# A change to a kernel

A Trainium2 kernel in raw Bass. Each change is traced through the code before it is run; then its result is given, and at the end why.

## The inputs

From the reference program:

~~~python
D_MODEL = 2048
BATCH = 1
SEQ = 256
DEPTH = 1
DEC_BATCH = 8
DEC_SEQ = 8
PAST_LEN = 2048
PAGE_SIZE = 128
LRU_WIDTH = D_MODEL // 2
LRU_BLOCKS = 16
LRU_BLOCK = LRU_WIDTH // LRU_BLOCKS
LRU_C = 8.0
CONV_WIDTH = 4
DN_HEAD_DIM = 128
DN_HEADS = (D_MODEL // 2) // DN_HEAD_DIM
DN_DK = DN_HEAD_DIM
DN_DV = DN_HEAD_DIM
DN_QK = DN_HEADS * DN_DK
DN_VW = DN_HEADS * DN_DV
DN_CHUNK = 64
POOL_WIDTH = D_MODEL // 2
POOL_WINDOWS = (2, 4, 8, 16)
POOL_GROUPS = 4
POOL_GROUP = POOL_WIDTH // POOL_GROUPS
POOL_BUF = 15
D_FF = 4 * D_MODEL
EPS = 1e-6
IN_SPLITS = (LRU_WIDTH, LRU_WIDTH, DN_QK, DN_QK, DN_VW, DN_VW, DN_HEADS, DN_HEADS, POOL_WIDTH, D_MODEL, D_MODEL, D_MODEL)
D_IN = sum(IN_SPLITS)
kernel_name = 'hybrid_rglru_deltanet_pool_step'
~~~

The reference program's inputs, by name, type and shape:

~~~text
x_prompt: float32 [1, 256, 2048]
x_sample: float32 [8, 8, 2048]
state_lru_h: float32 [1, 8, 1024]
state_lru_conv: float32 [1, 8, 3, 1024]
state_dn_s: float32 [1, 8, 8, 128, 128]
state_dn_conv: float32 [1, 8, 3, 3072]
state_pool: float32 [1, 8, 15, 1024]
norm_mix: float32 [1, 2048]
w_in: float32 [1, 2048, 13328]
lru_conv_w: float32 [1, 4, 1024]
lru_conv_b: float32 [1, 1024]
lru_gate_a_w: float32 [1, 16, 64, 64]
lru_gate_a_b: float32 [1, 1024]
lru_gate_x_w: float32 [1, 16, 64, 64]
lru_gate_x_b: float32 [1, 1024]
lru_lambda: float32 [1, 1024]
dn_conv_w: float32 [1, 4, 3072]
dn_a_log: float32 [1, 8]
dn_dt_bias: float32 [1, 8]
dn_norm_w: float32 [1, 128]
pool_w: float32 [1, 4, 256, 256]
pool_scale: float32 [1, 1024]
w_br_lru: float32 [1, 1024, 2048]
w_br_dn: float32 [1, 1024, 2048]
w_br_pool: float32 [1, 1024, 2048]
w_out: float32 [1, 2048, 2048]
norm_mlp: float32 [1, 2048]
w_up: float32 [1, 2048, 8192]
w_down: float32 [1, 8192, 2048]
norm_final: float32 [2048]
~~~

## The kernel

This version passes the check below. Parts that the changes do not touch are left out, as marked.

~~~python
from contextlib import ExitStack
import numpy as np
import concourse.bass as bass
from concourse import mybir
ALU = mybir.AluOpType
ACT = mybir.ActivationFunctionType
F32 = mybir.dt.float32
F32R = mybir.dt.float32r
P = 128
D = 2048
NP, DB, DT = 256, 8, 8
NS = DB * DT
N = NP + NS
# ... lines 14 to 28 left out
C_MIX, C_MLP, C_FIN, C_CW = 0, KD, 2 * KD, 3 * KD
# ... lines 30 to 46 left out
class Chain:
    def __init__(self, eng, sem):
        self.eng, self.sem, self.n, self.loop = eng, sem, 0, None
    def link(self, ins):
        ins.then_inc(self.sem, 1)
        self.n += 1
        if self.loop is None:
            self.eng.wait_ge(self.sem, self.n)
        else:
            it, start, first, per = self.loop
            self.eng.wait_ge(self.sem, it * per + (self.n - first * per))
# ... lines 58 to 64 left out
def cols(t, index, width, lo=0, n=None, rows=P):
    n = width if n is None else n
    if isinstance(index, int):
        return t[0:rows, index * width + lo:index * width + lo + n]
    return t[0:rows, bass.ds(index * width + lo, n)]
def build(nc, A):
    with ExitStack() as ctx:
# ... lines 72 to 77 left out
        RAW, HI = sb("raw", RING * TILE), sb("hi", RING * TILE, F32R)
        LO = nc.alloc_sbuf_tensor_at("lo", [P, RING * TILE], F32R, offset=at_raw)
# ... lines 80 to 91 left out
        PRM = sb("params", NPAR)
        R = sb("rms_scale", N)
        GS = sb("gate", 2 * N)
        RN, BG = sb("qk_scale_rows", N), sb("beta_gamma_rows", N)
        RS, SELS = sb("rows_split", 2 * N, F32R), sb("row_pickers", 2 * P, F32R)
        COL = sb("token_columns", 3 * 56)
# ... lines 98 to 103 left out
        SELW = sb("sample_tokens", P)
# ... lines 105 to 111 left out
        def samples_of(t, lo):
            return t.rearrange("p (b x) -> p b x", b=DB)[:, :, lo:lo + DT]
        def scr(lo, n, rows=P):
            return SCR[0:rows, lo:lo + n]
        CI, CO, PAD = scr(0, CT * 24), scr(768, CT * 27), [scr(1632, 347), scr(1984, 347)]
        CV, TR, TI, TH, G2, GL, AA = (scr(2336 + 2 * N * i, 2 * N) for i in range(7))
        GWT = scr(2336 + 14 * N, 4 * P)
        SEG = scr(2336 + 14 * N + 4 * P, N, 16)
        FM = QKV[:, 18 * N:18 * N + 6 * P]
        ROW = [SCR[0:16, 2976 + N * i:2976 + N * (i + 1)] for i in (0, 1, 2, 3, 6, 7, 8, 9, 10, 11)]
        SQ8, SQA = MG[:, 0:8 * N], MG[:, 0:2 * N]
        GQ = (G2, G2, G2, MG[:, 14 * N:16 * N])
        HR = nc.alloc_sbuf_tensor_at("head_rows", [P, 2 * N], F32R, offset=at_qkv + 4 * 24 * N)
        RM = [HR[:, 0:N], HR[:, N:2 * N]]
# ... lines 126 to 136 stand in the diff
        XTC, XXC, YYC = W0[:, 0:3 * CB], U12[:, 0:3 * CB], YY[:, 0:3 * CB]
        assert o + 22 * P == 24 * N
        UP = scr(0, 910)
        SA, SB_ = scr(910, 910), scr(1820, 910)
        DD = scr(2730, 2 * N)
        PW = scr(3370, GROUPS * 2 * GW_)
        PI, PO = scr(5418, KW * DB * PB), scr(6378, KW * (DB + 1) * PB)
        ZT, O1 = scr(0, 2 * N), scr(2 * N, 2 * N)
        RO = scr(4 * N, N, 16)
        ZR = nc.alloc_sbuf_tensor_at("z_rows", [P, 2 * N], F32R, offset=at_qkv + 4 * 29 * N)
        ZRM = [ZR[:, 0:N], ZR[:, N:2 * N]]
        OSQ = scr(7 * N, 8 * N)
        OV, OT = scr(7 * N, N, 16), scr(8 * N, N, 16)
        RT = [scr(15 * N, N), scr(16 * N, N)]
        HF = scr(0, 2 * N)
        TF = scr(15 * N, 4 * 4)
        T0, T1, T2 = RT[0], RT[1], scr(17 * N, N)
        SQB, TOK = QKV[:, 16 * N:18 * N], scr(18 * N, 5 * 4)
        tokens = ((P, 0), (P, P), (NS, 2 * P))
        MB = [ctx.enter_context(nc.psum_tensor(f"main{i}", [P, 512], F32)) for i in range(4)]
        AX = [ctx.enter_context(nc.psum_tensor(f"aux{i}", [P, 512], F32)) for i in range(4)]
        def sem(name):
            return ctx.enter_context(nc.semaphore(name))
        raw_full = [sem(f"raw_full{i}") for i in range(RING)]
        hi_ready = sem("hi_ready")
        lo_ready, tile_used, evacuated = sem("lo_ready"), sem("tile_used"), sem("evacuated")
        (const_loaded, conv_in_loaded, ones_ready, masks_ready, xhi_ready, xlo_ready, sq_used, var_ready, sqrt_ready) = map(sem, (
            "const_loaded", "conv_in_loaded", "ones_ready", "masks_ready", "xhi_ready", "xlo_ready", "sq_used", "var_ready",
            "sqrt_ready"))
        x_loaded = [sem(f"x_loaded{i}") for i in range(8)]
        sqx_ready, sqx_pool, sqx_sum = sem("x_squares"), sem("x_squares_pool"), sem("x_squares_sum")
        prefix_ready, tail_copied, conv_ready, th_ready, qkv_ready = map(sem, (
            "prefix_ready", "tail_copied", "conv_ready", "th_ready", "qkv_ready"))
        (row_a, row_b, row_c, row_d, row_e, row_f, row_g, row_psum, row_cols, row_beg, qk_sq) = map(sem, (
            "row_abs", "row_exp", "row_one_plus", "row_ln", "row_decay", "row_decay_exp", "row_gamma", "row_psum",
            "row_cols", "row_exp_cols", "qk_sq"))
        (gw_loaded, gates_psum, gate_tanh, la_ready, a_ready, m_ready, root_ready, h_ready, lho_copied,
         gsq_ready, gin_ready, gth_ready) = map(sem, (
            "gw_loaded", "gates_psum", "gate_tanh", "log_a_ready", "a_ready", "one_minus_a2", "root_ready",
            "h_ready", "lho_copied", "gelu_sq", "gelu_in", "gelu_tanh"))
        of_ready, ohi_ready, o_ready = sem("of_ready"), sem("ohi_ready"), sem("o_ready")
        gate_ready, merged_ready, mhi_ready, mlo_ready = map(sem, (
# ... lines 179 to 189 stand in the diff
            "o_sq", "o_ss_psum", "o_scale_rows", "z_rows", "z_bcast", "z_tanh"))
        x2_loaded, sq2_ready, sq2_used, sq2_sum, xh2_ready, xg2_ready = map(sem, (
            "residual_loaded", "sq2_ready", "sq2_used", "sq2_sum", "xh2_ready", "xg2_ready"))
        hf_ready, hm_ready, out_ready = map(sem, ("relu2_hi", "relu2_lo", "out_ready"))
        (last_half, last_squared, last_summed, last_sums, tok_var, tok_root, tok_rms, rms_spread, gained) = map(sem, (
            "last_half", "last_squared", "last_summed", "last_sums", "token_var", "token_root", "token_rms",
            "rms_spread", "gained"))
        first_rms, first_spread, ident_ready = sem("first_rms"), sem("first_spread"), sem("ident_ready")
        out_stored, y_stored = sem("out_stored"), sem("y_stored")
        dve_step, act_step, pool_step = sem("dve_step"), sem("act_step"), sem("pool_step")
# ... lines 200 to 275 left out
        def _(pool):
# ... lines 277 to 351 left out
            ch.link(pool.tensor_copy(SELW[:, 0:NS].rearrange("p (b t) -> p b t", b=DB),
                                     ident.rearrange("p (b x) -> p b x", b=DB)[:, :, 0:DT]))
            ch.link(pool.tensor_tensor(BM[0:NS, 0:4], BM[0:NS, 0:4], BM[0:NS, 4:8], ALU.add))
# ... lines 355 to 365 left out
            def history(strip, strips_done, ct, evac):
# ... lines 367 to 369 left out
                for m in range(2):
                    ins = pool.tensor_copy(
                        PAD[m][:, NP + 3:347].rearrange("p (b t) -> p b t", b=DB)[:, :, 0:CW - 1],
                        cols(CI, ct, 24, 24 * m, 24).rearrange("p (b t) -> p b t", b=DB))
                ins.then_inc(prefix_ready, 1)
                pool.wait_ge(evacuated, evac)
                for m in range(2):
                    pool.tensor_copy(cols(CO, ct, 27, 27 * m, 3), PAD[m][:, NP:NP + 3])
                    ins = pool.tensor_copy(
                        cols(CO, ct, 27, 27 * m + 3, 24).rearrange("p (b t) -> p b t", b=DB),
# ... lines 380 to 384 left out
            def lru(it):
# ... lines 386 to 389 left out
                for m in range(2):
                    pool.tensor_copy(cols(LHO, it, 18, 9 * m, 1), TR[:, m * N + NP - 1:m * N + NP])
                    ins = pool.tensor_copy(cols(LHO, it, 18, 9 * m + 1, 8),
                                           TR[:, m * N + NP + DT - 1:(m + 1) * N:DT])
                ins.then_inc(lho_copied, 1)
            def gate_weights(it):
                pool.wait_ge(gates_psum, it)
                pool.dma_start(GWT, cols(A["gates"], it, 4 * P)).then_inc(gw_loaded, 16)
# ... lines 398 to 410 left out
            def head(h, following):
                pool.dma_start(SS.rearrange("p (b v) -> p b v", b=DB), A["s_in"][:, h].rearrange("b k v -> k b v")) \
                    .then_inc(ss_loaded, 16)
                pool.wait_ge(dt_exp, h + 1)
# ... lines 415 to 420 stand in the diff
                if following:
                    rows(h + 1).then_inc(rm_ready, 1)
                pool.wait_ge(dn_done, h + 1)
                pool.dma_start(A["s_out"][:, h].rearrange("b k v -> k b v"),
                               SS.rearrange("p (b v) -> p b v", b=DB)).then_inc(ss_stored, 16)
                pool.dma_start(A["p_out"][h], S1).then_inc(ss_stored, 16)
                if following:
                    pool.memset(XT[:, 0:NP], 0.0)
                    pool.memset(XX[:, 0:NP], 0.0).then_inc(x_cleared, 1)
                pool.wait_ge(ss_stored, h * 32 + 32)
            def clear_rows():
                pool.memset(XT, 0.0)
# ... lines 433 to 440 stand in the diff
                pool.sem_inc(rm_ready, 1)
            def half(h0):
                ch.link(pool.memset(WQS, 0.0))
                clear_rows()
                for h in range(h0, h0 + 3):
                    head(h, True)
                head(h0 + 3, False)
# ... lines 448 to 509 left out
        def walk(split, n0, per, it, tiles, after):
            for j in range(tiles):
                split(n0, per, it, j)
                for step in after.get(j + 1, ()):
                    step()
        def walk_ahead(split, n0, per, it, tiles, after):
            split(n0, per, it, 0)
            for j in range(tiles):
                if j + 1 < tiles:
                    split(n0, per, it, j + 1)
                for step in after.get(j + 1, ()):
# ... lines 521 to 524 left out
        def qkv_steps(rms, silu, rows):
# ... lines 526 to 530 left out
            for i, part in enumerate((0, 1, 6, 2, 4, 5)):
                steps.setdefault(10 + 4 * i, []).append(lambda part=part: rows(part))
            steps.setdefault(34, []).append(lambda: rows(3))
            return steps
        def down_tile(d):
# ... lines 536 to 551 stand in the diff
            return steps
        @block.scalar
        def _(act):
            ch = Chain(act, act_step)
            act.dma_start(PRM[:], A["params"]).then_inc(const_loaded, 16)
            act.dma_start(LH0[:], A["lru_h0"]).then_inc(const_loaded, 16)
            def split(n0, per, it, j):
# ... lines 559 to 562 left out
                act.activation(HI[:, slot * TILE:(slot + 1) * TILE], RAW[:, slot * TILE:(slot + 1) * TILE],
                               ACT.Copy).then_inc(hi_ready, 1)
# ... lines 565 to 570 left out
            for g in range(4):
# ... lines 572 to 574 left out
                for k in range(4 * g, 4 * g + 4):
                    if k % 2 == 0:
                        act.wait_ge(x_loaded[k // 2], 16)
                    act.activation(XH[:, k * N:(k + 1) * N], MG[:, k * N:(k + 1) * N], ACT.Copy,
                                   scale=PRM[:, C_MIX + k:C_MIX + k + 1]).then_inc(xhi_ready, 1)
# ... lines 580 to 586 left out
            def row_scalars(part):
# ... lines 588 to 594 left out
                if part == 2:
                    act.wait_ge(row_e, 1)
                    act.activation(ROW[8], ROW[7], ACT.Exp, scale=-1.0).then_inc(row_f, 1)
                    return
                if part == 3:
                    act.wait_ge(row_cols, 1)
                    for c, n in enumerate((P, P, NS)):
                        ins = act.activation(COL[0:n, c * 56 + 48:c * 56 + 56], COL[0:n, c * 56 + 8:c * 56 + 16],
# ... lines 603 to 606 left out
                act.activation(ROW[2], ROW[0], ACT.Tanh, scale=0.5)
# ... lines 608 to 620 left out
            for i, n in enumerate((28, 29, 30, 32)):
# ... lines 622 to 632 left out
            def lru_step(it, k):
                if k == 0:
                    act.wait_ge(gates_psum, it + 1)
                    for m in range(2):
                        act.activation(TR[:, m * N:(m + 1) * N], AX[2 * m][:, 0:N], ACT.Tanh, scale=0.5,
                                       bias=cols(PRM, it, 2, C_GA + m, 1))
                        ins = act.activation(TI[:, m * N:(m + 1) * N], AX[2 * m + 1][:, 0:N], ACT.Tanh, scale=0.5,
                                             bias=cols(PRM, it, 2, C_GX + m, 1))
                    ins.then_inc(gate_tanh, 1)
                elif k == 1:
# ... lines 643 to 646 left out
                elif k == 2:
                    act.wait_ge(m_ready, it + 1)
                    act.activation(TR, TH, ACT.Sqrt, scale=-1.0).then_inc(root_ready, 1)
                elif k == 3:
                    act.wait_ge(evacuated, it * 4 + (LRU_T + 4 + BANKS))
                    act.activation(GQ[it], GL, ACT.Square).then_inc(gsq_ready, 1)
                elif k == 4:
                    act.wait_ge(gin_ready, it + 1)
                    act.activation(GQ[it], GQ[it], ACT.Tanh, scale=0.7978845608028654).then_inc(gth_ready, 1)
                elif k == 5:
                    act.wait_ge(of_ready, it + 1)
                    act.activation(cols(OH, it, 2 * N), GL, ACT.Copy).then_inc(ohi_ready, 1)
                    act.wait_ge(lho_copied, it + 1)
            def lru(it, after):
                walk_ahead(split, LRU_N, 8, it, 8, after)
# ... lines 662 to 664 left out
            def gate(it, s, t0, g0):
                act.wait_ge(evacuated, it * 8 + (t0 + 4 * s + 2 + BANKS))
                act.activation(GS[:], GS[:], ACT.Tanh, scale=0.5).then_inc(gate_ready, 1)
            def dn_step(h, k):
                if k == 0:
                    act.wait_ge(bc_psum, h + 1)
                    act.wait_ge(dt_ready, h + 1)
                    act.activation(DTM, DTM, ACT.Exp).then_inc(dt_exp, 1)
                    act.activation(EG, AX[2][:, 0:N], ACT.Exp)
                    act.activation(VT, cols(QKV, h, N, V0), ACT.Copy).then_inc(vt_ready, 1)
                elif k == 1:
                    act.wait_ge(tok_psum, h + 1)
                    for c, n in enumerate((P, P, NS)):
# ... lines 678 to 699 stand in the diff
                else:
                    own = joined({8: [lambda: gate(it, 0, t0, 0)]}, dn_steps(dn_step, it + h0, False))
# ... lines 702 to 708 stand in the diff
            gated(0, GPL_N, GPL_T, 0, {4: [lambda k=k: lru_step(3, k) for k in (0, 3, 1, 4, 2)], 6: [lambda: lru_step(3, 5)]})
            for it in range(1, 4):
                gated(it, GPL_N, GPL_T, 0, late(it - 1, GPL_T, 0))
            def pool_hi(g):
                act.wait_ge(of_ready, 4 + g + 1)
                act.activation(OH[:, 2 * g * N:2 * (g + 1) * N], DD, ACT.Copy).then_inc(ohi_ready, 1)
# ... lines 715 to 718 left out
            def o_squares():
                act.wait_ge(dn_done, HEADS)
                act.activation(OSQ, QKV[:, V0:V0 + 8 * N], ACT.Square).then_inc(osq_ready, 1)
            def z_gate(s):
                act.wait_ge(evacuated, Z_T + 2 * s + 2 + BANKS)
                act.activation(ZT, GS[:], ACT.Tanh, scale=0.5).then_inc(zr_tanh, 1)
                act.wait_ge(of_ready, 8 + s + 1)
                act.activation(OH[:, 2 * s * N:2 * (s + 1) * N], O1, ACT.Copy).then_inc(ohi_ready, 1)
            walk(split, Z_N, 16, 0, 16, {**late(3, GPP_T, 4), 4: [o_squares], 6: [lambda: root(3)],
                                         8: [lambda: z_gate(0)], 12: [lambda: z_gate(1)], 16: [lambda: z_gate(2)]})
            def merged_hi(strip):
                act.wait_ge(merged_ready, strip + 1)
                act.activation(cols(MH, strip, 2 * N), cols(MG, strip, 2 * N), ACT.Copy, scale=0.5) \
                    .then_inc(mhi_ready, 1)
            def gated_dn(it, after):
                walk(split, GPD_N, 12, it, 12, {**after, 8: [lambda: gate(it, 0, GPD_T, 0)],
                                                10: [lambda: merged_hi(it * 2)]})
            def late_dn(it):
                return {2: [lambda: gate(it, 1, GPD_T, 0)], 4: [lambda: merged_hi(it * 2 + 1)]}
# ... lines 738 to 740 left out
            def residual(s):
# ... lines 742 to 744 left out
                act.activation(GS[:], cols(X2, s, 2 * N), ACT.Square).then_inc(sq2_ready, 1)
                for m in range(2):
                    ins = act.activation(cols(XH, s, 2 * N, m * N, N), cols(X2, s, 2 * N, m * N, N), ACT.Copy,
                                         scale=cols(PRM, s, 2, C_MLP + m, 1))
                ins.then_inc(xh2_ready, 1)
            def out(it, after):
                walk(split, OUT_N, 8, it, 8, {**after, 8: [lambda: residual(it * 2)]})
# ... lines 752 to 754 left out
            def relu2(it, s):
# ... lines 756 to 759 left out
                act.activation(OH[:, 2 * s * N:2 * (s + 1) * N], HF, ACT.Copy).then_inc(hf_ready, 1)
            def mlp(it, after):
                ups_ = {8 + 4 * s: [lambda s=s: relu2(it, s)] for s in range(4)}
                walk(split, MLP_N, 32, it, 32, {**ups_, **after})
            def last_squares(d):
# ... lines 765 to 767 left out
                if d < 6:
                    for c in (2 * d, 2 * d + 1):
                        ins = act.activation(MG[:, c * N:(c + 1) * N], X2[:, c * N:(c + 1) * N], ACT.Copy,
                                             scale=PRM[:, C_FIN + c:C_FIN + c + 1])
# ... lines 772 to 787 left out
        def _(dve):
# ... lines 789 to 792 left out
            def tt(out, a, b, op):
                return dve.tensor_tensor(out, a, b, op)
# ... lines 795 to 799 left out
            def split(n0, per, it, j):
# ... lines 801 to 803 left out
                tt(LO[:, t], RAW[:, t], HI[:, t].bitcast(F32), ALU.subtract).then_inc(lo_ready, 1)
# ... lines 805 to 825 left out
            for g in range(4):
                split(0, 8, 0, 2 * g)
                for k in range(4 * g, 4 * g + 4):
                    dve.wait_ge(xhi_ready, k + 1)
                    c = slice(k * N, (k + 1) * N)
                    stt(XL[:, c], MG[:, c], PRM[:, C_MIX + k:C_MIX + k + 1], XH[:, c].bitcast(F32),
                        ALU.mult, ALU.subtract).then_inc(xlo_ready, 1)
# ... lines 833 to 903 left out
            def silu(strip, part):
# ... lines 905 to 912 left out
                else:
                    dve.wait_ge(th_ready, strip + 1)
                    stt(cols(QKV, strip, 2 * N), TH, 1.0, CV, ALU.add, ALU.mult).then_inc(qkv_ready, 1)
# ... lines 916 to 999 left out
            def lru_step(it, k):
# ... lines 1001 to 1041 left out
                else:
                    dve.wait_ge(ohi_ready, it + 1)
                    tt(cols(OL, it, 2 * N), GL, cols(OH, it, 2 * N).bitcast(F32), ALU.subtract).then_inc(o_ready, 1)
# ... lines 1045 to 1056 left out
            def gate(n0, t0, it, s):
                tile_done(n0, 12, it, 6 * s + 3)
                dve.wait_ge(evacuated, it * 8 + (t0 + 4 * s + BANKS))
                for m in range(2):
                    tt(GS[:, m * N:(m + 1) * N], MB[m][:, 0:N], R[:], ALU.mult).then_inc(evacuated, 1)
            def merge(n0, t0, g0, it, s, branch):
# ... lines 1063 to 1070 left out
                dve.wait_ge(evacuated, it * 8 + (t0 + 4 * s + 4 + BANKS))
# ... lines 1072 to 1096 left out
            def dn_step(h, k):
                if k == 0:
                    dve.wait_ge(bc_psum, h + 1)
                    for c, (n, lo, hi) in enumerate(((P, 0, P), (P, P, 2 * P), (NS, NP, N))):
                        ins = ts(DTM[0:n, lo:hi], AX[2][0:n, lo:hi], cols(COL, h, 1, c * 56 + 8, 1, n),
                                 ALU.subtract, 0.0, ALU.min)
                    ins.then_inc(dt_ready, 1)
                    link(tt(KT, cols(QKV, h, N, 8 * N), AX[0][:, 0:N], ALU.mult))
                    tt(QT, cols(QKV, h, N), AX[1][:, 0:N], ALU.mult)
                    tt(KB, KT, AX[3][:, 0:N], ALU.mult).then_inc(khat_ready, 1)
                elif k == 1:
                    dve.wait_ge(tok_psum, h + 1)
                    dve.wait_ge(dtm_ready, h + 1)
                    tt(LT[:, 0:NP], AX[0][:, 0:NP], DTM[:, 0:NP], ALU.mult)
                    link(tt(LT[0:NS, NP:N], AX[1][0:NS, N:N + NS], DTM[0:NS, NP:N], ALU.mult))
                    for i in range(4):
                        ins = tt(blocks(YYC, i), diagonal(LT, i), mask(0, i), ALU.mult)
                    link(ins)
                    tt(XTC[:, 0:2 * CB].rearrange("p (u c) -> p u c", u=2), mask(5),
                       YYC[:, 0:2 * CB].rearrange("p (u c) -> p u c", u=2), ALU.subtract)
                    link(tt(XTC[0:NS, 2 * CB:3 * CB], CM[0:NS, 5 * CB:6 * CB], YYC[0:NS, 2 * CB:3 * CB], ALU.subtract))
                    dve.transpose(XXC[:, 0:2 * CB], XTC[:, 0:2 * CB])
                    dve.transpose(XXC[0:NS, 2 * CB:3 * CB], XTC[0:NS, 2 * CB:3 * CB]).then_inc(x_ready, 1)
                    for n, c in both:
                        tt(QKD[0:n, c], AX[1][0:n, c], DTM[0:n, c], ALU.mult)
                elif k < 15 and k % 2:
                    level = (k - 3) // 2
                    dve.wait_ge(y_psum, h * 6 + (level + 1))
                    if level < SMALL_LEVELS:
                        ins = tt(YYC[:, 0:2 * CB].rearrange("p (u c) -> p u c", u=2),
                                 AX[0][:, 0:2 * CB].rearrange("p (u c) -> p u c", u=2), mask(level + 1), ALU.mult)
                        if level < 2:
                            ins = tt(YYC[0:NS, 2 * CB:3 * CB], AX[0][0:NS, 2 * CB:3 * CB],
                                     CM[0:NS, (level + 1) * CB:(level + 2) * CB], ALU.mult)
# ... lines 1131 to 1136 left out
                elif k < 15:
                    level = (k - 4) // 2
                    dve.wait_ge(z_psum, h * 6 + (level + 1))
                    if level < SMALL_LEVELS - 1:
                        ins = tt(XTC[:, 0:2 * CB], XTC[:, 0:2 * CB], AX[0][:, P:P + 2 * CB], ALU.subtract)
                        c = slice(2 * CB, 3 * CB)
                        if level == 0:
                            ins = tt(XTC[0:NS, c], XTC[0:NS, c], AX[0][0:NS, P + 2 * CB:P + 3 * CB], ALU.subtract)
                        if level == 1:
                            for i in range(2):
                                r = slice(CB * i, CB * (i + 1))
                                ins = tt(XT[r, NP + CB * i:NP + CB * (i + 1)], XTC[r, c], AX[0][r, P + 2 * CB:P + 3 * CB],
                                         ALU.subtract)
                        link(ins)
                        ins = dve.transpose(XXC[:, 0:2 * CB], XTC[:, 0:2 * CB])
                        if level == 0:
                            ins = dve.transpose(XXC[0:NS, c], XTC[0:NS, c])
                        ins.then_inc(x_ready, 1)
                    elif level == SMALL_LEVELS - 1:
                        link(tt(XTC[:, 0:2 * CB], XTC[:, 0:2 * CB], AX[0][:, P:P + 2 * CB], ALU.subtract))
# ... lines 1157 to 1160 left out
                        for i in range(4):
                            dve.tensor_copy(diagonal(XT, i, 2), XTC[CB * i:CB * (i + 1), 0:2 * CB]
                                            .rearrange("p (u c) -> p u c", u=2))
                    else:
                        ins = tt(XT[:, 0:NP], XT[:, 0:NP], AX[3][:, 0:NP], ALU.subtract)
                        if level < 5:
                            link(ins)
# ... lines 1168 to 1184 stand in the diff
                    for b in range(DB):
                        t = NP + DT * b + DT - 1
                        c = slice(b * P, (b + 1) * P)
                        ins = stt(SS[:, c], SS[:, c], EG[:, t:t + 1], AX[b // 4][:, b % 4 * P:(b % 4 + 1) * P],
                                  ALU.mult, ALU.add)
# ... lines 1190 to 1196 stand in the diff
                elif h0 is not None:
                    own = joined(own, dn_steps(dn_step, it + h0, False))
# ... lines 1199 to 1208 stand in the diff
                steps[2].insert(1, gate1)
                return steps
            gated(0, GPL_N, GPL_T, 0, 0, 0, {4: [lambda k=k: lru_step(3, k) for k in (3, 0, 4, 1, 5, 2, 6)],
                                            5: [lambda: lru_step(3, 7)]})
            for it in range(1, 4):
                gated(it, GPL_N, GPL_T, 0, 0, 0, late(it - 1, GPL_N, GPL_T, 0, 0, 0))
            ups = UP.rearrange("p (m c) -> p m c", m=2)
            def pool_sums(g):
                w = 2 << g
                tile_done(POOL_N, 16, 0, 4 * g + 3)
                if g == 0:
                    dve.wait_ge(ss_stored, 4 * 32)
# ... lines 1221 to 1228 left out
                for i in range(g + 1):
                    dst = (SA, SB_)[i % 2].rearrange("p (m c) -> p m c", m=2)
                    lo, s = (2 << i) - 1, 1 << i
                    link(tt(dst[:, :, lo:455], src[:, :, lo:455], src[:, :, lo - s:455 - s], ALU.add))
# ... lines 1233 to 1235 left out
                for m in range(2):
                    tt(DD[:, m * N:m * N + 16], F16[:, 16 * m:16 * (m + 1)], ups[:, m, PB:PB + 16], ALU.subtract)
                    stt(DD[:, m * N + 16:m * N + NP], src[:, m, PB + 16:PB + NP], 1.0 / w,
                        ups[:, m, PB + 16:PB + NP], ALU.mult, ALU.subtract)
                    v3 = lambda t: t[:, m, PB + NP:455].rearrange("p (b t) -> p b t", b=DB)[:, :, PB:PB + DT]
                    ins = stt(DD[:, m * N + NP:(m + 1) * N].rearrange("p (b t) -> p b t", b=DB), v3(src), 1.0 / w,
                              v3(ups), ALU.mult, ALU.subtract)
                ins.then_inc(d_ready, 1)
            def pool_out(g):
# ... lines 1245 to 1251 left out
                tt(OL[:, c], DD, OH[:, c].bitcast(F32), ALU.subtract).then_inc(o_ready, 1)
# ... lines 1253 to 1266 left out
            def z_out(s):
# ... lines 1268 to 1280 left out
                tt(OL[:, c], O1, OH[:, c].bitcast(F32), ALU.subtract).then_inc(o_ready, 1)
# ... lines 1282 to 1286 left out
            dve.wait_ge(ss_stored, HEADS * 32)
# ... lines 1288 to 1316 left out
            def relu2(it, s):
# ... lines 1318 to 1323 left out
                tt(OL[:, c], HF, OH[:, c].bitcast(F32), ALU.subtract).then_inc(hm_ready, 1)
# ... lines 1325 to 1368 left out
        def _(pe):
# ... lines 1370 to 1374 left out
            def tile(n0, per, t0, tper, it, j, t, kb, blocks, xh, xl, wait=None, between=(), half=None):
# ... lines 1376 to 1379 left out
                for m in range(2):
                    if kb == 0:
                        pe.wait_ge(evacuated, it * tper + (t0 + t + m + 1))
# ... lines 1383 to 1438 left out
            def strip(n0, per, t0, tper, it, j, t, xh, xl, waits=None, tiles=4, between=None):
# ... lines 1440 to 1481 left out
            wide_x, wide_k, wide_v = (scr(lo, 3 * P) for lo in (5 * N + 64, 6 * N + 64, 2 * N))
# ... lines 1483 to 1487 left out
            def dn_step(h, k, first):
                def mm(out, a, b):
                    return pe.matmul(out, a, b, start=True, stop=True)
                if k == 0:
# ... lines 1492 to 1494 left out
                    if not (isinstance(h, int) and h == 0):
                        pe.wait_ge(dn_done, h)
                    lo, hi = SELS[:, 0:P], SELS[:, P:2 * P]
                    mm(AX[2][:, 0:N], hi, RM[1])
                    mm(AX[0][:, 0:N], hi, RM[0])
                    mm(AX[1][:, 0:N], lo, RM[0])
                    mm(AX[3][:, 0:N], lo, RM[1]).then_inc(bc_psum, 1)
                elif k == 1:
# ... lines 1503 to 1505 left out
                    for lo in (0, P):
                        mm(AX[0][:, lo:lo + P], KT[:, lo:lo + P], KB[:, lo:lo + P])
                        mm(AX[1][:, lo:lo + P], KT[:, lo:lo + P], QT[:, lo:lo + P])
                    mm(AX[1][:, NP:NP + P].rearrange("p (g n) -> p g n", g=2), wide_k[:, NP:NP + P], QKS)
# ... lines 1510 to 1513 left out
                elif k < 15 and k % 2:
                    level = (k - 3) // 2
                    pe.wait_ge(x_ready, h * 7 + (level + 1))
                    if level < SMALL_LEVELS:
                        for u, i, r, c, at in tiles32(level):
                            ins = mm(AX[0][r, c], LT[r, at], XXC[r, c])
                    else:
                        if level == SMALL_LEVELS:
                            pe.wait_ge(tok_scaled, h + 1)
                        for lo in (0, P):
                            ins = mm(AX[1][:, lo:lo + P], LT[:, lo:lo + P], XX[:, lo:lo + P])
                    ins.then_inc(y_psum, 1)
                elif k < 15:
                    level = (k - 4) // 2
                    pe.wait_ge(y_ready, h * 6 + (level + 1))
                    if level < SMALL_LEVELS:
                        for u, i, r, c, at in tiles32(level):
                            ins = mm(AX[0][r, P + CB * u:P + CB * (u + 1)], YYC[r, c], XTC[r, c])
                    else:
                        for lo in (0, P):
                            ins = mm(AX[3][:, lo:lo + P], YY[:, lo:lo + P], XT[:, lo:lo + P])
# ... lines 1535 to 1563 stand in the diff
                    pe.matmul(AX[3][:, NP:N], WS, ident.rearrange("p (b x) -> p b x", b=DB)[:, :, DT:2 * DT],
                              start=False, stop=True)
                    mm(AX[2][:, 0:P], KDC[:, P:2 * P], U12[:, 0:P])
                    for i in range(2):
                        ins = mm(AX[i][:, 0:512], KDC[32 * i:32 * (i + 1), 2 * P:3 * P], WX[32 * i:32 * (i + 1), :])
                    ins.then_inc(fin_psum, 1)
            def gated(it, n0, t0, h0, first, o0, between=None):
# ... lines 1571 to 1577 stand in the diff
                                between[j] = list(between.get(j, ())) + [(b, lambda h=h, k=k: dn_step(h, k, first))]
                for s in range(2):
                    strip(n0, 12, t0, 8, it, 6 * s, 4 * s, XH, XL, between=between)
                    strip(n0, 12, t0, 8, it, 6 * s + 4, 4 * s + 2, OH, OL,
                          waits=(lambda i: (o_ready, o0 + 2 * (i + 1))) if first is not None and s == 0 else None,
# ... lines 1583 to 1586 left out
            def pool_product(g):
                pe.wait_ge(d_ready, g + 1)
                if g == 0:
                    pe.wait_ge(pool_loaded, 32)
                    pe.wait_ge(dn_done, 4)
# ... lines 1592 to 1606 left out
            def o_sums():
                pe.wait_ge(osq_ready, 1)
                pe.wait_ge(dn_done, HEADS)
# ... lines 1610 to 1712 left out
~~~

## The check

Each version is built for the chip and then run in the instruction-level simulator with its race detector on. The run must end, and the outputs must be finite and agree with the reference within bounds. A version can fail by a data race, a semaphore race, a deadlock, NaN or inf, wrong values, a read of memory that it has not written, or a refusal by the build. The simulator fills memory that was never written with NaN and refuses most reads of bytes that still belong to an earlier tile.

## Change 1, to the kernel above

~~~diff
--- before.py
+++ after.py
@@ -126,11 +126,11 @@
         WX = scr(2 * N, 4 * P, NS)
         VT, XX, YY = scr(2 * N, N), scr(3 * N, N), scr(4 * N, N)
         o = 5 * N + 64
-        XT, KT, QT, KB, EG, WK1, QG1, WQS, DTM, LT, QKD = (
+        XT, KT, QT, KB, EG, KG1, QG1, WQS, DTM, LT, QKD = (
             scr(o, N), scr(o + N, N), scr(o + 2 * N, N), scr(o + 3 * N, N), scr(o + 4 * N, N),
             scr(o + 5 * N, P), scr(o + 5 * N + P, P), scr(o + 5 * N + 2 * P, 32 * DB), scr(o + 7 * N, N), scr(o + 8 * N, N), scr(o + 9 * N, N))
         o += 10 * N
-        VB, KBG, KDC = scr(o, 3 * P), scr(o + 3 * P, 3 * P), scr(o + 6 * P, 3 * P)
+        VB, KDC = scr(o, 3 * P), scr(o + 6 * P, 3 * P)
         W0, U12, S1, WS = scr(o + 9 * P, P), scr(o + 10 * P, 2 * P), scr(o + 12 * P, P), scr(o + 13 * P, P)
         SS = scr(o + 14 * P, DB * P)
         QKS = scr(2 * N + 3 * N + 64 + 2 * N, 2 * N).rearrange("p (g n) -> p g n", g=2)[:, :, NP:N]
@@ -179,11 +179,11 @@
             "gate_ready", "merged_ready", "merged_hi_ready", "merged_lo_ready"))
         (rm_ready, bc_psum, dt_ready, dt_exp, dtm_ready, qg_ready, khat_ready, vt_ready, tok_psum, tok_scaled,
          x_cleared, x_ready, y_psum, y_ready, z_psum, uw_psum, w0_ready, s1_psum, s1_ready, ws_ready,
-         w1_psum, w_ready, fin_psum, dn_done, ss_loaded, ss_stored) = map(sem, (
+         w1_psum, w_ready, fin_psum, dn_done, ss_loaded, ss_stored, r2_ready, r1_ready, u1_psum, u1_ready) = map(sem, (
             "dn_rows", "dn_bcast_psum", "dn_decay_in", "dn_decay_exp", "dn_decay_masked", "dn_qg", "dn_khat",
             "dn_v_copied", "dn_tok_psum", "dn_tok_scaled", "dn_x_cleared", "dn_x", "dn_y_psum", "dn_y",
             "dn_z_psum", "dn_uw_psum", "dn_w0", "dn_s1_psum", "dn_s1", "dn_ws", "dn_w1_psum", "dn_w", "dn_fin_psum",
-            "dn_done", "dn_state_loaded", "dn_state_stored"))
+            "dn_done", "dn_state_loaded", "dn_state_stored", "dn_rhs_samples", "dn_rhs", "dn_u1_psum", "dn_u1"))
         pool_loaded, pfx_ready, ptail_copied, d_ready, py_psum = map(sem, (
             "pool_loaded", "pool_prefix", "pool_tail", "pool_d", "pool_psum"))
         osq_ready, o_ss_psum, ro_ready, zm_ready, zb_psum, zr_tanh = map(sem, (
@@ -415,6 +415,8 @@
                 pool.tensor_tensor(DTM, DTM, MASKI[:], ALU.mult).then_inc(dtm_ready, 1)
                 pool.wait_ge(khat_ready, h + 1)
                 pool.wait_ge(vt_ready, h + 1)
+                pool.tensor_tensor(KG1, KB[:, P:2 * P], EG[:, P:2 * P], ALU.mult)
+                pool.tensor_tensor(samples_of(WQS, 0), samples_of(KB[:, NP:N], 0), samples_of(EG[:, NP:N], 0), ALU.mult)
                 pool.tensor_tensor(QG1, QT[:, P:2 * P], EG[:, P:2 * P], ALU.mult)
                 pool.tensor_tensor(samples_of(WQS, DT), samples_of(QT[:, NP:N], 0), samples_of(EG[:, NP:N], 0),
                                    ALU.mult).then_inc(qg_ready, 1)
@@ -433,8 +435,7 @@
                 ch.link(pool.memset(XX[:, 0:NP], 0.0))
                 pool.sem_inc(x_cleared, 1)
                 pool.memset(QKD[NS:P, NP:N], 0.0)
-                for t in (VB, KBG):
-                    pool.memset(t[NS:P, 2 * P:3 * P], 0.0)
+                pool.memset(VB[NS:P, 2 * P:3 * P], 0.0)
                 ch.link(pool.memset(U12[NS:P, P:2 * P], 0.0))
             def clear_decay():
                 ch.link(pool.memset(DTM, 0.0))
@@ -536,16 +537,16 @@
             return 16 + d // 2 * 4 + 2 + d % 2
         def dn_place(k, peeled):
             if peeled:
-                after = (0, 6, 6, 13, 16, 20, 23, 27, 29, 32, 34, 38, 40, 44, 46, 48, 51, 54, 59)[k]
+                after = (0, 6, 6, 13, 16, 20, 23, 27, 29, 32, 34, 38, 40, 44, 46, 48, 51, 54, 58, 62)[k]
                 return 5 + after // 8, after % 8
             if k < 6:
                 return ((1, 7), (2, 5), (2, 5), (4, 1), (4, 4), (4, 7))[k]
             if k < 11:
                 return (5 + (k - 6) // 2, (2, 6)[k % 2])
-            return (5 + (k - 6) // 2, (3, 7)[k % 2]) if k < 18 else (11, 6)
+            return (5 + (k - 6) // 2, (3, 7)[k % 2])
         def dn_steps(step, h, late):
             steps = {}
-            for k in (0, 1, *range(3, 19)):
+            for k in (0, 1, *range(3, 20)):
                 pos = dn_place(k, False)[0] + 4
                 if (pos > 12) == late:
                     steps.setdefault(pos - 12 * late, []).append(lambda k=k: step(h, k))
@@ -678,22 +679,18 @@
                         act.activation(VB[0:n, c * P:(c + 1) * P], AX[2][0:n, c * P:(c + 1) * P], ACT.Copy,
                                        scale=cols(COL, h, 1, c * 56 + 16, 1, n))
                     for c, n in enumerate((P, P, NS)):
-                        act.activation(KBG[0:n, c * P:(c + 1) * P], AX[3][0:n, c * P:(c + 1) * P], ACT.Copy,
-                                       scale=cols(COL, h, 1, c * 56 + 48, 1, n))
-                    for c, n in enumerate((P, P, NS)):
                         ins = act.activation(KDC[0:n, c * P:(c + 1) * P], AX[3][0:n, c * P:(c + 1) * P], ACT.Copy,
                                              scale=cols(COL, h, 1, c * 56 + 40, 1, n))
                     ins.then_inc(tok_scaled, 1)
                 elif k == 15:
                     act.wait_ge(uw_psum, h + 1)
-                    act.activation(W0, AX[0][:, 0:P], ACT.Copy)
-                    act.activation(U12[:, 0:P], AX[0][:, P:2 * P], ACT.Copy)
-                    act.activation(U12[0:NS, P:2 * P], AX[0][0:NS, 2 * P:3 * P], ACT.Copy)
-                    act.activation(samples_of(WQS, 0), samples_of(AX[1][:, NP:N], 0), ACT.Copy, scale=-1.0)
-                    act.activation(WK1, AX[1][:, P:2 * P], ACT.Copy, scale=-1.0).then_inc(w0_ready, 1)
+                    act.activation(W0, AX[0][:, 0:P], ACT.Copy).then_inc(w0_ready, 1)
                 elif k == 16:
                     act.wait_ge(s1_psum, h + 1)
                     act.activation(S1, AX[2][:, 0:P], ACT.Copy).then_inc(s1_ready, 1)
+                elif k == 18:
+                    act.wait_ge(u1_psum, h + 1)
+                    act.activation(U12[:, 0:P], AX[0][:, P:2 * P], ACT.Copy).then_inc(u1_ready, 1)
             def gated(it, n0, t0, h0, after):
                 if it == 0:
                     own = {8: [lambda: gate(0, 0, t0, 0)], 9: [lambda: dn_step(h0, 0)], 11: [lambda: dn_step(h0, 1)]}
@@ -702,7 +699,8 @@
                 walk(split, n0, 12, it, 12, joined(after, own))
             def late(it, t0, h0):
                 if it == 0:
-                    return {3: [lambda: gate(0, 1, t0, 0)], 4: [lambda: dn_step(h0, 15), lambda: dn_step(h0, 16)]}
+                    return {3: [lambda: gate(0, 1, t0, 0)], 4: [lambda: dn_step(h0, 15), lambda: dn_step(h0, 16)],
+                            5: [lambda: dn_step(h0, 18)]}
                 steps = dn_steps(dn_step, it + h0, True)
                 steps[2].insert(1, lambda: gate(it, 1, t0, 0))
                 return steps
@@ -1168,17 +1166,20 @@
                             for i in (0, 2):
                                 ins = dve.transpose(beside(XX, i + 1, i), beside(XT, i, i + 1))
                         ins.then_inc(x_ready, 1)
+                elif k == 15:
+                    dve.wait_ge(uw_psum, h + 1)
+                    dve.tensor_copy(WS, AX[2][:, 2 * P:3 * P]).then_inc(ws_ready, 1)
                 elif k == 16:
                     dve.wait_ge(s1_psum, h + 1)
-                    dve.wait_ge(s1_ready, h + 1)
-                    dve.tensor_copy(WS, AX[2][:, 2 * P:3 * P]).then_inc(ws_ready, 1)
+                    tt(VB[0:NS, 2 * P:3 * P], VB[0:NS, 2 * P:3 * P], AX[1][0:NS, 2 * P:3 * P], ALU.subtract) \
+                        .then_inc(r2_ready, 1)
                 elif k == 17:
                     dve.wait_ge(w1_psum, h + 1)
-                    tt(U12[:, 0:P], U12[:, 0:P], AX[1][:, P:2 * P], ALU.add)
-                    link(tt(U12[0:NS, P:2 * P], U12[0:NS, P:2 * P], AX[1][0:NS, 2 * P:3 * P], ALU.add))
+                    tt(VB[:, P:2 * P], VB[:, P:2 * P], AX[1][:, P:2 * P], ALU.subtract).then_inc(r1_ready, 1)
+                    link(dve.tensor_copy(U12[0:NS, P:2 * P], AX[0][0:NS, 2 * P:3 * P]))
                     tt(WX.rearrange("p (b v) -> p b v", b=4), U12[0:NS, None, P:2 * P].to_broadcast([NS, 4, P]),
                        BM[0:NS, 0:4, None].to_broadcast([NS, 4, P]), ALU.mult).then_inc(w_ready, 1)
-                elif k == 18:
+                elif k == 19:
                     dve.wait_ge(fin_psum, h + 1)
                     dve.tensor_copy(cols(QKV, h, N, V0), AX[3][:, 0:N])
                     stt(S1, S1, EG[:, NP - 1:NP], AX[2][:, 0:P], ALU.mult, ALU.add)
@@ -1190,7 +1191,7 @@
                     ins.then_inc(dn_done, 1)
             def gated(it, n0, t0, g0, h0, branch, after):
                 gate0, merge0 = lambda: gate(n0, t0, it, 0), lambda: merge(n0, t0, g0, it, 0, branch)
-                dn = [lambda k=k: dn_step(h0, k) for k in range(19)]
+                dn = [lambda k=k: dn_step(h0, k) for k in range(20)]
                 own = {8: [gate0], 10: [merge0]}
                 if h0 is not None and it == 0:
                     own = {8: [gate0, dn[0]], 10: [dn[1]], 11: [dn[3], merge0, dn[4]], 12: [dn[5], dn[6]]}
@@ -1199,10 +1200,10 @@
                 walk(split, n0, 12, it, 12, joined(after, own))
             def late(it, n0, t0, g0, h0, branch):
                 gate1, merge1 = lambda: gate(n0, t0, it, 1), lambda: merge(n0, t0, g0, it, 1, branch)
-                dn = [lambda k=k: dn_step(h0, k) for k in range(19)]
+                dn = [lambda k=k: dn_step(h0, k) for k in range(20)]
                 if h0 is not None and it == 0:
                     return {1: [dn[7], dn[8]], 2: [dn[9], dn[10], dn[11]], 3: [dn[12], gate1, dn[13], dn[14]],
-                            4: [dn[16]], 5: [dn[17], merge1, dn[18]]}
+                            4: [dn[15], dn[16]], 5: [dn[17], merge1], 6: [dn[19]]}
                 if h0 is None:
                     return {2: [gate1], 4: [merge1]}
                 steps = joined({4: [merge1]}, dn_steps(dn_step, it + h0, True))
@@ -1535,29 +1536,33 @@
                     ins.then_inc(z_psum, 1)
                 elif k == 15:
                     pe.wait_ge(x_ready, h * 7 + 7)
-                    for c in range(3):
-                        mm(AX[0][:, c * P:(c + 1) * P], wide_x[:, c * P:(c + 1) * P], VB[:, c * P:(c + 1) * P])
-                    for c, lo, hi in ((1, P, 2 * P), (2, NP, N)):
-                        ins = mm(AX[1][:, lo:hi], KBG[:, c * P:(c + 1) * P], XT[:, lo:hi])
+                    pe.wait_ge(qg_ready, h + 1)
+                    pe.wait_ge(ss_loaded, h * 16 + 16)
+                    mm(AX[0][:, 0:P], XT[:, 0:P], VB[:, 0:P])
+                    for r in range(2):
+                        for j in range(4):
+                            b = 2 * j + r
+                            ins = pe.matmul(AX[2][32 * j:32 * (j + 1), 2 * P:3 * P],
+                                            WQS[:, 32 * b - 16 * r:32 * b - 16 * r + 32], SS[:, b * P:(b + 1) * P],
+                                            start=r == 0, stop=r == 1)
                     ins.then_inc(uw_psum, 1)
                 elif k == 16:
                     pe.wait_ge(w0_ready, h + 1)
-                    pe.wait_ge(qg_ready, h + 1)
-                    pe.wait_ge(ss_loaded, h * 16 + 16)
-                    mm(AX[3][:, 0:P], W0, QKD[:, 0:P])
-                    for r in range(2):
-                        for j in range(4):
-                            b = 2 * j + r
-                            pe.matmul(AX[2][32 * j:32 * (j + 1), 2 * P:3 * P], WQS[:, 32 * b - 16 * r:32 * b - 16 * r + 32],
-                                      SS[:, b * P:(b + 1) * P], start=r == 0, stop=r == 1)
-                    mm(AX[2][:, 0:P], KDC[:, 0:P], W0).then_inc(s1_psum, 1)
+                    pe.wait_ge(ws_ready, h + 1)
+                    mm(AX[2][:, 0:P], KDC[:, 0:P], W0)
+                    mm(AX[1][:, 2 * P:3 * P], SELW[:], WS)
+                    mm(AX[3][:, 0:P], W0, QKD[:, 0:P]).then_inc(s1_psum, 1)
                 elif k == 17:
                     pe.wait_ge(s1_ready, h + 1)
-                    pe.wait_ge(ws_ready, h + 1)
-                    mm(AX[1][:, P:2 * P], WK1, S1)
-                    mm(AX[1][:, 2 * P:3 * P], SELW[:], WS).then_inc(w1_psum, 1)
+                    pe.wait_ge(r2_ready, h + 1)
+                    mm(AX[1][:, P:2 * P], KG1, S1)
+                    mm(AX[0][:, 2 * P:3 * P], wide_x[:, 2 * P:3 * P], VB[:, 2 * P:3 * P]).then_inc(w1_psum, 1)
                 elif k == 18:
+                    pe.wait_ge(r1_ready, h + 1)
+                    mm(AX[0][:, P:2 * P], XT[:, P:2 * P], VB[:, P:2 * P]).then_inc(u1_psum, 1)
+                elif k == 19:
                     pe.wait_ge(w_ready, h + 1)
+                    pe.wait_ge(u1_ready, h + 1)
                     pe.matmul(AX[3][:, P:2 * P], S1, QG1, start=True, stop=False)
                     pe.matmul(AX[3][:, P:2 * P], U12[:, 0:P], QKD[:, P:2 * P], start=False, stop=True)
                     pe.matmul(AX[3][:, NP:N], U12[:, P:2 * P], QKD[:, NP:N], start=True, stop=False)
@@ -1571,7 +1576,7 @@
                 between = dict(between or {})
                 if h0 is not None:
                     for h in (h0, it + h0) if it == 1 else (it + h0,):
-                        for k in (0, 1, *range(3, 19)):
+                        for k in (0, 1, *range(3, 20)):
                             j, b = dn_place(k, h == h0)
                             j -= 12 * (it + h0 - h)
                             if 0 <= j < 12:
~~~

### Trace

1. Hunks, in order.
- Names: WK1 becomes KG1 (same columns); KBG goes.
- Semaphores: r2_ready, r1_ready, u1_psum, u1_ready are added.
- Pool: KG1 and the K part of WQS are now products of KB and EG, before qg_ready. The KBG memset goes.
- Placement: steps run to k=19; the peeled table gets 58 and 62.
- ScalarE: KBG copies go; k=15 copies only W0; k=18 copies U12[:, 0:P] from AX[0].
- ScalarE `late`: k=18 at position 5.
- VectorE: k=15 copies WS from AX[2]; k=16 updates the VB samples from AX[1]; k=17 updates VB chunk 1 from AX[1] and copies U12 samples from AX[0]; k=19 is the old 18.
- VectorE lists go to 20, with 15 and 16 at position 4, 17 at 5, 19 at 6.
- TensorE: k=15 to 19 rewritten over AX[0..3]; ranges to 20.

2. Is the algebra still right? Before, U = T·VB − (T·KBG)·S. Now it is T·(VB − KG·S). KB = KT times the AX[3] broadcast, the KB that LT is built from, and EG = Exp(AX[2]), so KG1 = KB·EG plays the role of KBG, transposed. The sign moved from `scale=-1.0` to `ALU.subtract`. For the samples, `WQS[:, 32*b - 16*r : +32]`: with b=0, r=0 it takes columns 0..31, K at 0..7 and Q at 8..15. With b=1, r=1 it takes 16..47, with K landing at output rows 16..23. With b=7, r=1 it takes 208..239, rows 112..119. SELW picks offsets 0..7 of each 16, giving K·S at row 8b+t, which matches VB's samples. The ident slice DT:2*DT later picks Q·S. The values agree.

3. New operands on Pool: KB and EG are ready by `pool.wait_ge(khat_ready, h + 1)` and `vt_ready`, the latter incremented behind EG's activation. ScalarE's EG write has a later instruction carrying the increment, and the strict FIFO of that engine is the printed arrangement for QG1 too. All operands are SBUF, so GpSimd may touch them. Each Pool product uses the same partitions in and out, and none of them touches what another writes, so here the Q7 cores need no barrier. WQS's columns 16..31 of each b stay zero from `pool.memset(WQS, 0.0)`. KG1 is rewritten for the next head only after `pool.wait_ge(dn_done, h + 1)`.

4. Removed KBG: its memset and three activations go together, and no printed line still reads it. VB's rows NS..P of chunk 2 keep their zero from `pool.memset(VB[NS:P, 2 * P:3 * P], 0.0)`, and the new subtraction writes only 0:NS.

5. k=15 on TensorE: it waits x_ready 7h+7, qg_ready and ss_loaded, then writes AX[0][:, 0:P] and AX[2][32j.., 2P:3P]. Is AX[2] free? ScalarE's reads of the V tokens end before tok_scaled, which TensorE awaited at level SMALL_LEVELS. The r=0 and r=1 matmuls accumulate per quadrant, with start only on r=0; each quadrant's start clears its own bits, so nothing open is lost. After uw_psum ScalarE reads AX[0] and VectorE reads AX[2]: two banks, no meeting.

6. k=16: TensorE waits w0_ready and ws_ready, so both those reads are done before it writes AX[2][:, 0:P], AX[1][:, 2P:3P] and AX[3][:, 0:P]. The increment on the last matmul covers all three, as MATMULs complete in order. Then ScalarE reads AX[2] and VectorE reads AX[1]. Different banks again, which explains why the old `dve.wait_ge(s1_ready, h + 1)` could go.

7. k=17: TensorE waits s1_ready and r2_ready, then writes AX[1][:, P:2P] and AX[0][:, 2P:3P]. AX[1]'s reader is finished by r2_ready and AX[0]'s by w0_ready. It increments w1_psum on the second.

8. VectorE's k=17 in issue order:
`tt(VB[:, P:2 * P], ..., AX[1][:, P:2 * P], ALU.subtract).then_inc(r1_ready, 1)`
`link(dve.tensor_copy(U12[0:NS, P:2 * P], AX[0][0:NS, 2 * P:3 * P]))`.
The increment sits on the first instruction; the AX[0] read follows it. TensorE's k=18 is `pe.wait_ge(r1_ready, h + 1)` and then `mm(AX[0][:, P:2 * P], XT[:, P:2 * P], VB[:, P:2 * P])`. Does anything hold that write until the copy is over? For h=0, r1_ready reaches 1 when the tt completes; the copy starts at about that moment, and the matmul may start too. The write covers partitions 0..127, bytes 512..1023 of bank AX[0]; the read covers partitions 0..63, bytes 1024..1535 of the same bank. They share quadrants 0 and 1. The PSUM page says that a TensorE write and a VectorE read in one bank × quadrant collide even on disjoint columns.

9. Could another wait order them? Between w1_psum and k=18 TensorE runs main strips. In the unpeeled places k=17 is (10, 7) and k=18 is (11, 3). VectorE runs its k=17 at 10+4=14, after the split of tile 13, while TensorE in tile 11 needs only splits up to 11. The gate evacuation inserted at late position 2 comes before that k=17. Peeled: TensorE k=18 sits in tile 12, VectorE k=17 after the split of tile 16. No increment that follows the copy is awaited by k=18; the first is w_ready, awaited in k=19. The link's dve_step wait holds VectorE only. A late copy therefore stays unordered with the write, for every head.

10. The same copy against ScalarE's k=18 read of AX[0][:, P:2P]: it waits u1_psum, which descends from r1_ready and not from the copy. That is a second unordered pair in bank AX[0], here two readers.

11. Deadlock? Order of needs: w1_psum → r1_ready → u1_psum → u1_ready, with w_ready from VectorE alone → k=19 → fin_psum → dn_done. No cycle. Peeled lead: k=18 in tile 12 waits on work behind split 16, as old k=18 in tile 12 waited for w_ready behind split 16. dn_done now comes behind split 17, needed by k=0 in tile 13, the same lead of four. RING's value is left out, but the lead has not grown.

12. k=19 waits w_ready and u1_ready before it writes AX[0] and AX[1] over 512 columns, so the copy and the U12 read are closed there. S1, QG1 and QKD are unchanged.

13. Weighing: values, initialisation and progress all close. What remains is the AX[0] bank, written by TensorE in k=18 on the strength of r1_ready alone while VectorE's next instruction reads it. It arises in every head, and the tt's completion releases both parties at nearly the same time. The ScalarE read is a second case, met later. The forecast is a race report on this PSUM bank, with the small doubt that the detector looks only at exact bytes.

Verdict before the run: it fails with a data race (chance of passing: 8 in 100).

### Result

The version failed with a data race.

~~~text
PsumBankConflict: PSUM bank conflict (core 0): PE WRITE(aux0) and the earlier DVE READ(aux0) both use PSUM bank 4, partitions 0-31, and nothing orders them: the earlier instruction is DVE instruction #657 and engine PE is only synchronized with DVE instructions through #656.
Prior Instruction I-5110 : DVE TensorCopy out=[dt.float32@scratch_58_set+6272:[[7680, 64], [1, 128]]] in=[dt.float32@aux0_set+256:[[512, 64], [1, 128]]]  update:S[dve_step]++1
Current Instruction I-10183 :  PE Matmult wait:S[dn_rhs]>=1 out=[dt.float32@aux0_set+128:[[512, 128], [1, 128]]] in=[dt.float32@scratch_58_set+4992:[[7680, 128], [1, 128]], dt.float32@scratch_58_set+1792:[[7680, 128], [1, 128]]] start_tensor_calc=True stop_tensor_calc=True tile_size=(128, 128) tile_position=(0, 0)  update:S[dn_u1_psum]++1
~~~

## Trying a fix

Step 8 found it. DVE #656 is the VB subtraction carrying `r1_ready` (dn_rhs); #657 is the U12 copy reading aux0+256. PE waits dn_rhs>=1, then writes aux0+128 in the same bank. The copy has to precede that increment; reordering also closes step 10's pair.

~~~diff
--- before.py
+++ after.py
@@ -1176,6 +1176,6 @@
                 elif k == 17:
                     dve.wait_ge(w1_psum, h + 1)
+                    link(dve.tensor_copy(U12[0:NS, P:2 * P], AX[0][0:NS, 2 * P:3 * P]))
                     tt(VB[:, P:2 * P], VB[:, P:2 * P], AX[1][:, P:2 * P], ALU.subtract).then_inc(r1_ready, 1)
-                    link(dve.tensor_copy(U12[0:NS, P:2 * P], AX[0][0:NS, 2 * P:3 * P]))
                     tt(WX.rearrange("p (b v) -> p b v", b=4), U12[0:NS, None, P:2 * P].to_broadcast([NS, 4, P]),
                        BM[0:NS, 0:4, None].to_broadcast([NS, 4, P]), ALU.mult).then_inc(w_ready, 1)
~~~

The copy completes under its link wait before the subtraction that raises `r1_ready`, so PE's k=18 write and ScalarE's later read both follow it. `w1_psum` already covers both PSUM inputs, each call still has one link, and WX still comes after that wait. No semaphore or space is added. The remaining risk is a second fault behind the first, such as a left-out line that touches the moved operands, or a placement deadlock; the printed waits show neither. Chance of passing: 88 in 100.

The patched version deadlocked.

~~~text
DeadlockException: Deadlock detected!
simulate(): machine quiescent with 52 timeline(s) still parked — deadlock:
  core 0 I-10236: parked on DeviceAcquire { device: Engine { engine: PE, component: WAIT_STAGE }, role: OTHER, parts: DeviceParts { mask: 65535, mode: 0 } }
  core 0 I-10236: parked on SemWait { wait: SyncWait { sync_type: semaphore, id: 188, ant_name: Some("dn_done"), wait_mode: sem_ge_imm, wait_value: Some(1), wait_reg: None }, receive_overhead_ns: 29 }
  core 0 I-10237: parked on DeviceAcquire { device: Engine { engine: PE, component: WAIT_STAGE }, role: OTHER, parts: DeviceParts { mask: 65535, mode: 0 } }
  core 0 I-10238: parked on DeviceAcquire { device: Engine { engine: PE, component: WAIT_STAGE }, role: OTHER, parts: DeviceParts { mask: 65535, mode: 0 } }
[cut]
~~~

### A second try, on top of the first

The first fault is gone; a deadlock that it hid now shows. PE is parked on dn_done>=1, cut off there: the wait of k=0 for head 1, after which bc_psum reaches 2. The first `dn_done` comes from VectorE's k=19, which change 1 put under key 6 of the peeled `late`. For head 1, `dn_place(0, False)` is (1, 7), so `dn_steps` puts VectorE's k=0 under 1+4=5. `joined(after, own)` puts it in that list, likely behind the late steps, as the old key 5 needed. VectorE then waits for bc_psum 2 under key 5 and never reaches key 6: a cycle with PE, which step 11 missed. k=19 has to stand under key 5, where the old last step stood. Its operands come from PE k=19 in tile 12; the unpeeled k=19 lands under key 3.

~~~diff
--- before.py
+++ after.py
@@ -1204,5 +1204,5 @@
                 if h0 is not None and it == 0:
                     return {1: [dn[7], dn[8]], 2: [dn[9], dn[10], dn[11]], 3: [dn[12], gate1, dn[13], dn[14]],
-                            4: [dn[15], dn[16]], 5: [dn[17], merge1], 6: [dn[19]]}
+                            4: [dn[15], dn[16]], 5: [dn[17], merge1, dn[19]]}
                 if h0 is None:
                     return {2: [gate1], 4: [merge1]}
~~~

VectorE raises dn_done before it waits for head 1's bc_psum, so PE's k=0 is released. The k=19 wait on fin_psum needs PE in tile 12, ScalarE's k=18 under key 5 and w_ready from k=17, all reachable without another split. The tile lead returns to that of the working kernel. What remains is a race or a value fault that only the later heads would show; the printed waits and unpeeled places suggest none. Chance of passing: 90 in 100.

The patched version passed the check.

The run confirms both repairs together in the simulator, not on a chip. The patch cures both faults. It gives up the overlap of the U12 copy with k=18, and the VB subtraction now waits for the link. The first try's "the printed waits show neither" is false: the printed lines show VectorE's head-1 k=0 under key 5, before key 6. The body of `joined` is not printed, so the order inside one key was inferred, and the passing run agrees with it; that key 5 comes before key 6 does not rest on it.

## Why change 1 failed

The deciding rule comes from the PSUM page of the Trainium skill: accesses by two engines must be ordered by bank × quadrant, not by address. Before the change, ScalarE copied these AX[0] values before it raised `w0_ready`, and TensorE wrote nothing to AX[0] between k=15 and k=18.

The second fault has its own rule: an engine runs its steps in list order, so a step that raises a semaphore has to stand before any step of that engine whose wait descends from it. The old `5: [dn[17], merge1, dn[18]]` kept `dn_done` ahead of the next head's k=0.

A chip can be harmed by the first fault as well: overlapping accesses raise `PSUM_COLLISION` and mostly give the reader wrong data. Whether they overlap on a given execution was not run.

The trace in hindsight. The forecast of a race was right. Steps 8 and 9 decided it: the pair, the bank and the quadrants hold, and so do the places (10, 7) and (11, 3) and peeled 58 in tile 12. The result settles step 13's doubt, "the detector looks only at exact bytes": the detector reports disjoint columns of one bank. Step 10's second pair was not reported; in the patched version the copy comes before `r1_ready`, and so before ScalarE's read.

Step 11 is wrong on progress. Its "No cycle" follows the semaphores of one head and leaves out VectorE's own order, in which the next head's k=0 under key 5 stands before `dn[19]` under key 6. Its count of four tiles is right for both k=18 and `dn_done`, but "the lead has not grown" holds only for the largest lead: that of `dn_done` over k=0 in tile 13 grew from three to four. Step 13's claim that progress closes falls with it. The race stopped the first run, so only the second run showed the deadlock.

To carry over. When an increment is attached to one instruction and a later instruction of the same engine still reads or writes a PSUM bank, check whether a waiter on another engine reads or writes that bank in the same quadrants, even when the columns differ, with nothing else to order the two. When a step moves to a later place in an engine's list, check which steps it now stands behind, and whether one of them waits for what it raises.
